# A change to a kernel

A Trainium2 kernel in raw Bass for eight cores. Each change is traced through the code before it is run; then its result is given, and at the end why.

## The inputs

From the reference program:

~~~python
D_MODEL = 1024
BATCH = 1
SEQ = 512
DEPTH = 1
N_META = 16
D_RNN = D_MODEL
N_RNN_BLOCKS = 4
RNN_BLOCK = D_RNN // N_RNN_BLOCKS
CONV_WIDTH = 4
LRU_C = 8.0
POOL_WINDOWS = (2, 4, 8, 16)
N_POOL_GROUPS = len(POOL_WINDOWS)
D_POOL = D_MODEL // 2
POOL_GROUP = D_POOL // N_POOL_GROUPS
N_BRANCH = 2
D_IN_PROJ = 2 * D_RNN + D_POOL + N_BRANCH * D_MODEL
PEER_HEADS = 8
PEER_NKEYS = 128
N_EXPERTS = PEER_NKEYS * PEER_NKEYS
PEER_DK = 256
PEER_HALF = PEER_DK // 2
PEER_TOPK = 16
PEER_TOKENS_PER_STEP = 256
ALPHA = (2.0 * DEPTH) ** 0.25
BETA = (8.0 * DEPTH) ** -0.25
LN_EPS = 1e-5
kernel_name = "hybrid_rglru_pool_peer_deepnorm"
_drawn_inputs = setup_inputs
def setup_inputs(seed: int = 0) -> dict:
    key = jax.random.key(seed)
    ks = jax.random.split(key, 26)
    f32 = jnp.float32
    nrm = lambda k, shape, scale: jax.random.normal(k, shape, f32) * scale
    L = DEPTH
    u_a = jax.random.uniform(ks[11], (L, D_RNN), f32, minval=0.9, maxval=0.999)
    a_base = u_a ** (1.0 / LRU_C)
    return {
        "x": nrm(ks[0], (BATCH, SEQ, D_MODEL), 1.0),
        "meta": nrm(ks[1], (N_META, D_MODEL), 1.0),
        "ln_in_g": 1.0 + nrm(ks[2], (D_MODEL,), 0.02),
        "ln_in_b": nrm(ks[3], (D_MODEL,), 0.02),
        "w_in": nrm(ks[4], (L, D_MODEL, D_IN_PROJ), D_MODEL ** -0.5),
        "conv_w": nrm(ks[5], (L, CONV_WIDTH, D_RNN), CONV_WIDTH ** -0.5),
        "conv_b": nrm(ks[6], (L, D_RNN), 0.01),
        "w_rg": nrm(ks[7], (L, N_RNN_BLOCKS, RNN_BLOCK, RNN_BLOCK), RNN_BLOCK ** -0.5),
        "b_rg": nrm(ks[8], (L, N_RNN_BLOCKS, RNN_BLOCK), 0.01),
        "w_ig": nrm(ks[9], (L, N_RNN_BLOCKS, RNN_BLOCK, RNN_BLOCK), RNN_BLOCK ** -0.5),
        "b_ig": nrm(ks[10], (L, N_RNN_BLOCKS, RNN_BLOCK), 0.01),
        "lru_L": jnp.log(a_base) - jnp.log1p(-a_base),
        "w_proj_a": nrm(ks[12], (L, D_RNN, D_MODEL), D_RNN ** -0.5),
        "pool_w": nrm(ks[13], (L, N_POOL_GROUPS, POOL_GROUP, POOL_GROUP), POOL_GROUP ** -0.5),
        "pool_scale": 1.0 + nrm(ks[14], (L, D_POOL), 0.02),
        "w_proj_b": nrm(ks[15], (L, D_POOL, D_MODEL), D_POOL ** -0.5),
        "w_out": nrm(ks[16], (L, D_MODEL, D_MODEL), BETA * D_MODEL ** -0.5),
        "ln1_g": 1.0 + nrm(ks[17], (L, D_MODEL), 0.02),
        "ln1_b": nrm(ks[18], (L, D_MODEL), 0.02),
        "w_q": nrm(ks[19], (L, D_MODEL, PEER_HEADS * PEER_DK), D_MODEL ** -0.5),
        "sub_keys": nrm(ks[20], (L, PEER_HEADS, 2, PEER_NKEYS, PEER_HALF), PEER_HALF ** -0.5),
        "expert_u": nrm(ks[21], (L, N_EXPERTS, D_MODEL), D_MODEL ** -0.5),
        "expert_v": nrm(ks[22], (L, N_EXPERTS, D_MODEL), BETA),
        "ln2_g": 1.0 + nrm(ks[23], (L, D_MODEL), 0.02),
        "ln2_b": nrm(ks[24], (L, D_MODEL), 0.02),
    }
def setup_inputs(seed=0):
    import zlib
    import numpy as np
    out = dict(_drawn_inputs(seed))
    spreads = {}
    factors = {'b_rg': 46.517, 'b_ig': 35.107, 'pool_scale': 3.332, 'ln2_g': 8.487, 'ln2_b': 8.286}
    for name, (base, spread) in spreads.items():
        noise = np.random.default_rng([zlib.crc32(name.encode()), seed]).standard_normal(out[name].shape)
        drawn = base * np.exp(spread * noise) if base else spread * noise
        out[name] = __import__('jax').numpy.asarray(drawn.astype(out[name].dtype))
    for name, factor in factors.items():
        out[name] = (out[name] * factor).astype(out[name].dtype)
    return out
~~~

## The kernel

This version passes the check below. Parts that the changes do not touch are left out, as marked.

~~~python
from contextlib import ExitStack
import concourse.bass as bass
from concourse import mybir
F32 = mybir.dt.float32
F32R = mybir.dt.float32r
U32 = mybir.dt.uint32
ALU = mybir.AluOpType
ACT = mybir.ActivationFunctionType
AX_X = mybir.AxisListType.X
CORES = 8
P = 128
D = 1024
HD = D // 2
META = 16
N = 512
OWN = N // CORES
SEQ = META + N
C = D // P
# ... lines 19 to 21 left out
PW = OWN + 16
HEADS = 8
KEYS = 128
TOPK = 16
ROUNDS = HEADS // 2
SLOTS = ROUNDS * TOPK
ALPHA = 2.0 ** 0.25
EPS = 1e-5
LRU_C = 8.0
NEG = -3.0e38
# ... lines 32 to 38 stand in the diff
CW, CB, BR, BI, LL, PSC, GIN, BIN, MASK = 0, 32, 40, 48, 56, 64, 68, 76, 84
RESETS = N // OWN - 1
NPAR = MASK + RESETS
RING = 16
BUFS = 8
PIECES = ((0,), (1,), (2, 3))
HEAD_COLS = 2 * P
# ... lines 46 to 56 stand in the diff
          + [("yb", k) for k in range(POOL_GROUPS)] + [("ya", k) for k in range(C)]
          + [(f"q{n}", k) for n in range(len(PIECES)) for k in range(len(PIECES[n]) * C // 2)])
POS = {name: i for i, name in enumerate(STREAM)}
CONSUMED = {}
for _name in STREAM:
    CONSUMED[_name] = 1 + sum((other[0] == "rnn") == (_name[0] == "rnn") for other in STREAM[:POS[_name]])
RNN = [("x", 0), ("x", 1), ("x", 2), ("x", 3), ("g", 0), ("x", 4), ("x", 5), ("g", 1), ("x", 6), ("x", 7),
       ("g", 2), ("g", 3)]
RNN_AT = {name: m for m, name in enumerate(RNN)}
class Steps:
    def __init__(self, eng, sem):
        self.eng, self.sem, self.n = eng, sem, 0
    def done(self, ins):
        ins.then_inc(self.sem, 1)
        self.n += 1
    def wait(self):
        self.eng.wait_ge(self.sem, self.n)
def layer(nc, xs_d, ln_d, par_d, ident_d, pair_d, sel_d, iota_d, poolw_d, wgr_d, wgl_d, wxp_d, wrnn_d,
# ... lines 75 to 81 left out
    def place(name, shape, dt, cursor=top):
        t = nc.alloc_sbuf_tensor_at(name, shape, dt, offset=cursor[0])
        cursor[0] += size(shape)
        assert cursor[0] <= nc.sbuf_usable_end, (name, cursor[0] - nc.sbuf_usable_end)
        return t
    ring = place("ring", [P, RING, D], F32)
    ident = place("ident", [P, P], F32)
    alpha_ident = place("alpha_ident", [P, P], F32)
    pair = place("pair", [P, P], F32)
    sel2 = place("sel2", [P, OWN], F32)
    iota = place("iota", [P, TOPK], F32)
# ... lines 93 to 102 stand in the diff
    htown = place("htown", [P, D], F32)
    ht32 = place("ht32", [P, C, PW], F32)
    gr = place("gr", [P, HD], F32)
    gelt = gr
    mgt = gr
    yat = place("yat", [P, C, OWN], F32)
    tha = place("tha", [P, HD], F32)
    thb = place("thb", [P, HD], F32)
# ... lines 111 to 116 left out
    ht_hi = place("ht_hi", [P, C, SEQ], F32R, r)
    ht_lo = place("ht_lo", [P, C, SEQ], F32R, r)
    whi = place("whi", [P, 2, D], F32R, r)
    wlo = place("wlo", [P, 2, D], F32R, r)
    xrp = place("xrp", [P, 2, CONV - 1 + SEQ], F32, r)
    xc_hi = place("xc_hi", [P, 4, SEQ], F32R, r)
    xc_lo = place("xc_lo", [P, 4, SEQ], F32R, r)
    at_x = [r[0]]
    X = place("X", [P, C, SEQ], F32, r)
    at_a = r[0]
    A = place("A", [P, 4, SEQ], F32, r)
    at_m = [r[0]]
    M = place("M", [P, 4, SEQ], F32, r)
    at_late = [r[0] + 2 * SEQ * 4]
    RT = place("RT", [P, 4, SEQ], F32, r)
    at_later = [r[0] + 2 * SEQ * 4]
    IT = place("IT", [P, 4, SEQ], F32, r)
    pooled = [place(f"pooled{g}", [P, C, OWN], F32, (at_late, at_later)[g // 2]) for g in range(POOL_GROUPS)]
    sums = place("sums", [P, 2, C, PW], F32, [at_a])
    assert 2 * C * PW <= 4 * SEQ and 2 * C * OWN <= 2 * SEQ
    htok = place("htok", [P, NT - 1, D], F32, at_x)
# ... lines 138 to 148 stand in the diff
    r_after_wo = r
    r = [region]
    h1dup = place("h1dup", [P, D], F32, r)
    junk = place("junk", [P, D], F32, r)
    h1t = place("h1t", [P, HD], F32, r)
    q = place("q", [P, D], F32, r)
    qt = place("qt", [P, D], F32, r)
    final = place("final", [P, HD], F32, r)
# ... lines 157 to 178 left out
    lnh = place("lnh", [P, 2, 2, HD], F32, r)
    keys = place("keys", [P, 2, D], F32, r)
    uv = place("uv", [P, BUFS, 2 * D], F32, r)
    with ExitStack() as ctx:
        ps = ctx.enter_context(nc.psum_tensor("ps", [P, 8, 512], F32))
        def sem(name):
            return ctx.enter_context(nc.semaphore(name))
        ring_in = [sem(f"ring_in{s}") for s in range(RING)]
        x_in = [sem(f"x_in{k}") for k in range(NT)]
        lnh_in, keys_in, wo_in, ident_in, par_in, const_in, pool_in = (
            sem(s) for s in ("lnh_in", "keys_in", "wo_in", "ident_in", "par_in", "const_in", "pool_in"))
        o_done, h1dup_in = sem("o_done"), sem("h1dup_in")
        alpha_ready = sem("alpha_ready")
        used = sem("used")
        rnn_hi, rnn_split = sem("rnn_hi"), sem("rnn_split")
# ... lines 194 to 201 stand in the diff
        x_done, x_evac, conv_done, xc_hi_done, xc_split = (
            sem(s) for s in ("x_done", "x_evac", "conv_done", "xc_hi_done", "xc_split"))
        ri_done, ri_evac, gi_done, a2_done, mm_done, mult_done, ya_ready = (
            sem(s) for s in ("ri_done", "ri_evac", "gi_done", "a2_done", "mm_done", "mult_done", "ya_ready"))
        pooled_ready, xp_ready, poolt_done, poolt_ready, mixt_done, mixt_ready = (
            sem(s) for s in ("pooled_ready", "xp_ready", "poolt_done", "poolt_ready", "mixt_done", "mixt_ready"))
        thb_ready, mrg_ready, mgt_done, mgt_act, mgt_dve = (
            sem(s) for s in ("thb_ready", "mrg_ready", "mgt_done", "mgt_act", "mgt_dve"))
        pst_ready, pst_done, nvar_ready, nsd_ready, h1_ready = (
            sem(s) for s in ("pst_ready", "pst_done", "nvar_ready", "nsd_ready", "h1_ready"))
        h1t_done, h1t_act, h1t_dve, q_done, q_ready, qt_done, qt_ready, s_ready = (
            sem(s) for s in ("h1t_done", "h1t_act", "h1t_dve", "q_done", "q_ready", "qt_done", "qt_ready", "s_ready"))
        idx_ready, ce_ready, cexp_done = sem("idx_ready"), sem("ce_ready"), sem("cexp_done")
        uv_in = [sem(f"uv_in{s}") for s in range(BUFS)]
        last_v_in = sem("last_v_in")
        z_ready, gz_ready, diag_ready, v_used = (
            sem(s) for s in ("z_ready", "gz_ready", "diag_ready", "v_used"))
# ... lines 219 to 224 stand in the diff
        Q_BANK, QT_BANK, S_BANK, F_BANK = (3, 0, 2), (4, 1, 3), (5, 6, 4), 7
        QUARTERS = HD // 2
        def ring_slot(name):
            return POS[name] % RING
        def ring_full(name):
            return ring_in[ring_slot(name)], 16 * (POS[name] // RING + 1)
        def multiplied(kind):
            return used, max(CONSUMED[name] for name in STREAM if name[0] == kind)
# ... lines 233 to 238 stand in the diff
            def source(name):
                kind, k = name
                rows = slice(k * P, (k + 1) * P)
                if kind == "rnn":
                    return wrnn_d[k]
                if kind == "xp":
                    return wxp_d[k]
                if kind[0] == "q":
                    return wq_d[k + sum(len(rounds) * C // 2 for rounds in PIECES[:int(kind[1])])]
                if kind in ("gla", "glb"):
                    return wgl_d["gla glb".split().index(kind), rows]
                return {"gr": wgr_d, "ya": wpa_d, "yb": wpb_d}[kind][rows]
            def stream(names):
                for name in names:
                    i = POS[name]
                    if i >= RING:
                        last = STREAM[i - RING]
                        sp.wait_ge(rnn_split if last[0] == "rnn" else used, CONSUMED[last])
                    sp.dma_start(ring[:, i % RING, :], source(name)).then_inc(ring_in[i % RING], 16)
            def rows_in(k):
                row, rows = TILES[k]
                sp.dma_start(tile_rows(k), xs_d[row:row + rows, :]).then_inc(x_in[k], 16)
            for k in range(3):
                rows_in(k)
            stream(STREAM[:6])
            rows_in(3)
            stream(STREAM[6:7])
            rows_in(4)
            stream(STREAM[7:POS[("xp", 0)]])
# ... lines 268 to 270 left out
            stream(STREAM[POS[("xp", 0)]:])
            sp.wait_ge(out_ready, 2)
            for half in range(2):
                sp.dma_start(out_d[:, half * HD:(half + 1) * HD], final[half * OWN:(half + 1) * OWN, :])\
# ... lines 275 to 277 left out
        def _(pool):
# ... lines 279 to 288 left out
            for copy in range(2):
                for half in range(2):
                    G.dma_start(h1dup[copy * OWN:(copy + 1) * OWN, half * HD:(half + 1) * HD],
                                h1[half * OWN:(half + 1) * OWN, :]).then_inc(h1dup_in, 16)
            for j in range(SLOTS):
# ... lines 294 to 303 left out
                else:
                    rows = uv_d.rearrange("e (h d) -> (e h) d", h=2)
                    for half, arrived in enumerate((uv_in[j % BUFS], last_v_in)):
                        G.indirect_dma_start(uv[:, j % BUFS, half * D:(half + 1) * D], None, rows,
# ... lines 308 to 310 left out
        def _(pe):
            mm = nc.tensor.matmul
            def three(out, lhi, llo, rhi, rlo, start, stop):
                mm(out, lhi, rhi, start=start, stop=False)
                mm(out, lhi, rlo, start=False, stop=False)
                return mm(out, llo, rhi, start=False, stop=stop)
            def halves(bank, stationary, tile, start, stop):
                for half in range(2):
                    last = mm(ps[half * OWN:(half + 1) * OWN, bank, :], stationary,
                              tile[:, half * HD:(half + 1) * HD], start=start, stop=stop)
                return last
            def own_product(kind, ks, bank, stationary, total):
                for k in ks:
                    pe.wait_ge(*ring_full((kind, k)))
                    halves(bank, stationary(k), ring[:, ring_slot((kind, k)), :], k == 0, k == total - 1)\
                        .then_inc(used, 1)
            def own_rows(k):
                return ht32[:, k, PW - OWN:PW]
            def logits_of(fill):
                for kind, k in logits(fill):
# ... lines 331 to 347 stand in the diff
                    if ready is not None:
                        pe.wait_ge(ready, b // per_bank + 1)
                    for j in range(b, min(b + per_bank, squares)):
                        out = ps[:, banks[j // per_bank], j % per_bank * P:(j % per_bank + 1) * P]
                        last = nc.tensor.transpose(out, src[:, at + j * P:at + (j + 1) * P], ident[:, :])
                    last.then_inc(done, 1)
            def keep_warm(times, bank):
                for _ in range(times):
                    nc.tensor.transpose(ps[:, bank, 0:P], ident[:, :], ident[:, :])
            def x_unit(c, half):
# ... lines 358 to 362 left out
                out = ps[:, X_BANK[u % 2], 0:cols.stop - cols.start]
                for k in range(C):
                    if u == 0 and k == C // 2:
                        pe.wait_ge(ht_split, 4)
                    w = slice(k * P, (k + 1) * P)
                    last = three(out, whi[:, m % 2, w], wlo[:, m % 2, w], ht_hi[:, k, cols], ht_lo[:, k, cols],
                                 k == 0, k == C - 1)
                last.then_inc(x_done, 1)
# ... lines 371 to 373 left out
            def gates_of(n):
# ... lines 375 to 377 left out
                for o in range(4):
                    for half in range(2):
# ... lines 380 to 382 left out
                        cols = SPAN[half]
                        for kc in range(2):
                            at = (o // 2) * 512 + kc * 256 + (o % 2) * P
                            x = (2 * n + kc) % 4
                            last = three(ps[:, RI_BANK[u % len(RI_BANK)], 0:cols.stop - cols.start],
                                         whi[:, m % 2, at:at + P], wlo[:, m % 2, at:at + P],
                                         xc_hi[:, x, cols], xc_lo[:, x, cols], kc == 0, kc == 1)
# ... lines 390 to 403 stand in the diff
            row_transposes(3)
            x_unit(1, 0)
            row_transposes(4)
            own_product("gr", range(6, C), GR_BANK, own_rows, C)
            logits_of(0)
            pe.wait_ge(ht_split, 2 * NT)
            x_unit(0, 1)
            x_unit(1, 1)
            pe.wait_ge(gr_ready, 1)
            square_transposes(GELT_BANK, gr, gelt_done)
# ... lines 414 to 418 left out
            for k in range(C):
# ... lines 420 to 422 left out
                for g in range(POOL_GROUPS):
                    if k == 0:
                        pe.wait_ge(pooled_ready, g + 1)
                    col = (k % 2) * HD + g * P
                    last = mm(ps[g % 2 * OWN:(g % 2 + 1) * OWN, XP_BANK, g // 2 * P:(g // 2 + 1) * P], pooled[g][:, k, :],
                              ring[:, ring_slot(name), col:col + P], start=k == 0 and g < 2, stop=k == C - 1 and g >= 2)
                if k % 2 == 1:
                    last.then_inc(used, 1)
# ... lines 431 to 438 left out
            for g in range(POOL_GROUPS):
                last = mm(ps[:, MIXT_BANK, g * OWN:(g + 1) * OWN], poolw[:, g, :], poolt[:, g, :],
                          start=True, stop=True)
            last.then_inc(mixt_done, 1)
# ... lines 443 to 450 left out
            own_product("yb", range(POOL_GROUPS), YB_BANK, lambda g: mixt[:, g, :], POOL_GROUPS)
            pe.wait_ge(alpha_ready, 1)
            pe.wait_ge(ri_evac, 4 * C)
            for k in range(C):
                half = k // (C // 2)
                mm(ps[half * OWN:(half + 1) * OWN, O_BANK, (k % 4) * P:(k % 4 + 1) * P],
                   own_rows(k), alpha_ident[:, :], start=k % 4 == 0, stop=False)
            def merged_out(j):
                return ps[:, MGT_BANK[j // 2], j % 2 * P:(j % 2 + 1) * P]
            for c in range(C):
                pe.wait_ge(ya_ready, c + 1)
                own_product("ya", range(c, c + 1), YA_BANK, lambda k: yat[:, k, :], C)
            pe.wait_ge(thb_ready, 1)
            for j in range(HD // P):
                mm(merged_out(j), thb[:, j * P:(j + 1) * P], ident[:, :], start=j % 2 == 0, stop=False)
            for b in range(2):
                pe.wait_ge(mrg_ready, b + 1)
                for j in (2 * b, 2 * b + 1):
                    last = mm(merged_out(j), tha[:, j * P:(j + 1) * P], ident[:, :], start=False, stop=j % 2 == 1)
                last.then_inc(mgt_done, 1)
# ... lines 471 to 479 left out
            for k in range(C):
                last = halves(O_BANK, merged_rows(k), wo[:, k, :], False, k == C - 1)
            last.then_inc(o_done, 1)
            keep_warm(WARM[1], S_BANK[0])
            pe.wait_ge(const_in, 48)
            pe.wait_ge(pst_ready, 1)
            mm(ps[:, PST_BANK[0], 0:2], pair[:, :], nstat[:, 0, 0:2], start=True, stop=True).then_inc(pst_done, 1)
            keep_warm(WARM[2], S_BANK[0])
            square_transposes(H1T_BANK, h1, h1t_done, ready=h1_ready)
            keep_warm(WARM[3], S_BANK[0])
# ... lines 490 to 492 left out
            for n, rounds in enumerate(PIECES):
                width, at = HEAD_COLS * len(rounds), HEAD_COLS * rounds[0]
                for k in range(C):
                    per = 2 // len(rounds)
                    name = (f"q{n}", k // per)
                    if k % per == 0:
                        pe.wait_ge(*ring_full(name))
                    for half in range(2):
                        col = (k % per) * 2 * width + half * width
                        last = mm(ps[half * OWN:(half + 1) * OWN, Q_BANK[n], 0:width], h1_rows(k),
                                  ring[:, ring_slot(name), col:col + width], start=k == 0, stop=k == C - 1)
                    if k % per == per - 1:
                        last.then_inc(used, 1)
# ... lines 506 to 509 left out
                for i, rd in enumerate(rounds):
                    for p in range(2):
                        for half in range(2):
                            key = (4 * half + 2 * (rd % 2) + p) * KEYS
                            query = (2 * rd + p) * P + half * OWN
                            last = mm(ps[half * OWN:(half + 1) * OWN, S_BANK[n], (2 * i + p) * KEYS:(2 * i + p + 1) * KEYS],
                                      qt[:, query:query + OWN], keys[:, rd // 2, key:key + KEYS], start=True, stop=True)
                last.then_inc(s_ready, 1)
            mm(ps[:, F_BANK, :], alpha_ident[:, :], h1[:, :], start=True, stop=False)
            for j in range(SLOTS):
# ... lines 520 to 522 left out
                halves(F_BANK, diag[:, j % 2, :], uv[:, j % BUFS, D:2 * D], False, j == SLOTS - 1).then_inc(v_used, 1)
                if SLOTS - 9 < j < SLOTS - 3:
                    keep_warm(WARM[4], X_BANK[0])
            pe.wait_ge(pst_ready, 2)
            mm(ps[:, PST_BANK[1], 0:2], pair[:, :], nstat[:, 1, 0:2], start=True, stop=True).then_inc(pst_done, 1)
        @block.scalar
        def _(act):
            S_ = nc.scalar
            ch = Steps(act, act_step)
            S_.dma_start(ident[:, :], ident_d).then_inc(ident_in, 16)
# ... lines 533 to 549 stand in the diff
                    act.wait_ge(*rnn_multiplied(m - 2))
                S_.activation(whi[:, m % 2, :], ring[:, ring_slot(("rnn", m)), :], ACT.Copy).then_inc(rnn_hi, 1)
# ... lines 552 to 560 stand in the diff
                act.wait_ge(x_done, u + 1)
                if c >= 2:
                    act.wait_ge(conv_done, c - 1)
                S_.activation(xrp[:, c % 2, CONV - 1 + cols.start:CONV - 1 + cols.stop],
                              ps[:, X_BANK[u % 2], 0:cols.stop - cols.start], ACT.Copy).then_inc(x_evac, 1)
# ... lines 566 to 593 stand in the diff
            ch.wait()
            S_.activation(lam[:, 1, :], lam[:, 0, :], ACT.Exp, scale=-1.0).then_inc(lam_e, 1)
            def xc_high(c):
                act.wait_ge(conv_done, c + 1)
                if c >= 4:
                    act.wait_ge(ri_done, 8 * ((c - 4) // 2) + 8)
                S_.activation(xc_hi[:, c % 4, :], X[:, c, :], ACT.Copy).then_inc(xc_hi_done, 1)
            def gates_out(n, outputs=range(4)):
# ... lines 602 to 604 left out
                for o in outputs:
                    for half in range(2):
# ... lines 607 to 610 left out
                        S_.activation((RT, IT)[o // 2][:, (2 * n + o % 2) % 4, cols],
                                      ps[:, RI_BANK[u % len(RI_BANK)], 0:cols.stop - cols.start], ACT.Tanh,
                                      bias=halfb[:, b:b + 1], scale=0.5).then_inc(ri_evac, 1)
            def decayed(c):
# ... lines 615 to 618 left out
                ch.done(S_.activation(A[:, c % 4, :], RT[:, c % 4, :], ACT.Exp, bias=four, scale=four))
            def decay_tanh(c):
                minus = lam[:, 10, c:c + 1]
                ch.done(S_.activation(M[:, c % 4, :], RT[:, c % 4, :], ACT.Tanh, bias=minus, scale=minus))
            def squared_decay(c):
                eight, rt = lam[:, 8, c:c + 1], RT[:, c % 4, :]
                ch.wait()
                S_.activation(rt, rt, ACT.Exp, bias=eight, scale=eight).then_inc(a2_done, 1)
# ... lines 627 to 630 left out
            def multiplier(c):
                act.wait_ge(mm_done, c + 1)
                S_.activation(M[:, c % 4, :], M[:, c % 4, :], ACT.Sqrt).then_inc(mult_done, 1)
            def mixed_out():
                act.wait_ge(mixt_done, 1)
                for g in range(POOL_GROUPS):
                    S_.activation(mixt[:, g, :], ps[:, MIXT_BANK, g * OWN:(g + 1) * OWN], ACT.Copy,
                                  scale=par[:, PSC + g:PSC + g + 1]).then_inc(mixt_ready, 1)
# ... lines 639 to 642 left out
            for b, bank in enumerate(GELT_BANK):
                act.wait_ge(gelt_done, b + 1)
                S_.activation(gelt[:, b * QUARTERS:(b + 1) * QUARTERS], ps[:, bank, 0:QUARTERS], ACT.Copy)\
# ... lines 646 to 661 left out
            S_.activation(xp[:, 0:QUARTERS], ps[:, XP_BANK, 0:QUARTERS], ACT.Copy).then_inc(xp_ready, 1)
            decay(1)
            act.wait_ge(poolt_done, 1)
            S_.activation(poolt[:, :, :].rearrange("p g t -> p (g t)"), ps[:, POOLT_BANK, 0:POOL_GROUPS * OWN],
                          ACT.Copy).then_inc(poolt_ready, 1)
# ... lines 667 to 682 left out
            ch.done(S_.activation(lam[:, 11, 1:2], lam[:, 11, 0:1], ACT.Tanh))
# ... lines 684 to 702 left out
            S_.activation(tha[:, :], ps[:, GLA_BANK, :], ACT.Tanh, scale=0.5).then_inc(th_ready, 1)
            act.wait_ge(*multiplied("glb"))
            S_.activation(thb[:, :], ps[:, GLB_BANK, :], ACT.Tanh, scale=0.5).then_inc(th_ready, 1)
            act.wait_ge(mgt_done, 1)
            S_.activation(mgt[:, 0:QUARTERS], ps[:, MGT_BANK[0], 0:QUARTERS], ACT.Copy, scale=0.5).then_inc(mgt_act, 1)
            def half_deviation(n):
                act.wait_ge(nvar_ready, n + 1)
                S_.activation(nstat[:, n, 7:8], nstat[:, n, 6:7], ACT.Sqrt).then_inc(nsd_ready, 1)
            half_deviation(0)
            act.wait_ge(h1t_done, 1)
            S_.activation(h1t[:, 0:QUARTERS], ps[:, H1T_BANK[0], 0:QUARTERS], ACT.Copy).then_inc(h1t_act, 1)
            for n, rounds in enumerate(PIECES):
                cols = slice(HEAD_COLS * rounds[0], HEAD_COLS * (rounds[-1] + 1))
                width = cols.stop - cols.start
                act.wait_ge(*multiplied(f"q{n}"))
                S_.activation(q[:, cols], ps[:, Q_BANK[n], 0:width], ACT.Copy).then_inc(q_ready, 1)
                act.wait_ge(qt_done, n + 1)
                S_.activation(qt[:, cols], ps[:, QT_BANK[n], 0:width], ACT.Copy).then_inc(qt_ready, 1)
            def weights_exp(rd):
                act.wait_ge(ce_ready, rd + 1)
                S_.activation(ce[:, rd, :], ce[:, rd, :], ACT.Exp).then_inc(cexp_done, 1)
            weights_exp(0)
            for j in range(SLOTS):
                if j in RETRIEVE_AT:
                    weights_exp(RETRIEVE_AT[j])
                act.wait_ge(z_ready, j + 1)
                S_.activation(gz[:, j:j + 1], z[:, j:j + 1], ACT.Gelu_apprx_tanh).then_inc(gz_ready, 1)
            half_deviation(1)
        @block.vector
# ... lines 732 to 801 stand in the diff
                ch.done(V.tensor_tensor(total[:, :, window - 1:], before[:, :, window - 1:],
                                        before[:, :, window - 1 - back:PW - back], ALU.add))
                ch.wait()
                V.scalar_tensor_tensor(pooled[g][:, :, :], total[:, :, PW - OWN:], 1.0 / window, own, ALU.mult,
                                       ALU.subtract).then_inc(pooled_ready, 1)
                before = total
            def lru_constants():
                dve.wait_ge(lam_e, 1)
                e, s, z2, p = lam[:, 1, :], lam[:, 3, :], lam[:, 4, :], lam[:, 5, :]
                ch.done(V.tensor_scalar(lam[:, 2, :], e, 2.0, None, ALU.add))
                ch.done(V.tensor_scalar(halfb[:, :], par[:, BR:BR + 2 * C], 0.5, None, ALU.mult))
# ... lines 813 to 815 left out
                ch.done(V.tensor_tensor(s, s, e, ALU.mult))
                ch.wait()
                ch.done(V.tensor_tensor(z2, s, s, ALU.mult))
                ch.wait()
                ch.done(V.tensor_scalar(p, z2, 1.0 / 17.0, None, ALU.mult))
                for k in (15, 13, 11, 9, 7, 5, 3):
                    ch.wait()
                    ch.done(V.scalar_tensor_tensor(p, p, 1.0 / k, z2, ALU.add, ALU.mult))
                ch.wait()
                ch.done(V.scalar_tensor_tensor(p, p, 1.0, s, ALU.add, ALU.mult))
                ch.done(V.tensor_scalar(lam[:, 6, :], par[:, LL:LL + C], 0.0, LRU_C, ALU.min, ALU.mult))
                ch.wait()
                ch.done(V.scalar_tensor_tensor(lam[:, 8, :], p, -2.0 * LRU_C, lam[:, 6, :], ALU.mult, ALU.add))
                ch.wait()
                ch.done(V.tensor_scalar(lam[:, 9, :], lam[:, 8, :], 0.5, None, ALU.mult))
                ch.done(V.tensor_scalar(lam[:, 10, :], lam[:, 8, :], -0.5, None, ALU.mult))
                ch.wait()
                dve.sem_inc(lam_ready, 1)
            cut = par[:, MASK:MASK + RESETS]
            def conv(c):
# ... lines 836 to 838 left out
                ch.done(V.tensor_tensor(halo, halo, cut.unsqueeze(2).to_broadcast([P, RESETS, CONV - 1]), ALU.mult))
                ch.wait()
                w = [par[:, CW + CONV * c + k:CW + CONV * c + k + 1] for k in range(CONV)]
                ch.done(V.tensor_scalar(y, x[:, CONV - 1:], w[CONV - 1], par[:, CB + c:CB + c + 1],
                                        ALU.mult, ALU.add))
                for k in range(CONV - 2, -1, -1):
                    ch.wait()
                    ins = V.scalar_tensor_tensor(y, x[:, k:k + SEQ], w[k], y, ALU.mult, ALU.add)
                    if k:
                        ch.done(ins)
                    else:
                        ins.then_inc(conv_done, 1)
            def xc_low(c):
                dve.wait_ge(xc_hi_done, c + 1)
                V.tensor_tensor(xc_lo[:, c % 4, :], X[:, c, :], xc_hi[:, c % 4, :].bitcast(F32), ALU.subtract)\
                    .then_inc(xc_split, 1)
            def gated_input(c):
                dve.wait_ge(ri_evac, 8 * (c // 2) + 4 + 2 * (c % 2) + 2)
                dve.wait_ge(xc_split, c + 1)
                V.scalar_tensor_tensor(X[:, c, :], IT[:, c % 4, :], 1.0, X[:, c, :], ALU.add, ALU.mult)\
                    .then_inc(gi_done, 1)
            def squared_multiplier(c):
                dve.wait_ge(a2_done, c + 1)
                starts = A[:, c % 4, 0:N].rearrange("p (m t) -> p m t", t=OWN)[:, 1:1 + RESETS, 0:1]
                ch.done(V.tensor_tensor(starts, starts, cut.unsqueeze(2), ALU.mult))
                V.scalar_tensor_tensor(M[:, c % 4, :], RT[:, c % 4, :], 1.0, M[:, c % 4, :], ALU.add, ALU.mult)\
                    .then_inc(mm_done, 1)
            def recurrence(c):
                dve.wait_ge(mult_done, c + 1)
                dve.wait_ge(gi_done, c + 1)
                ch.done(V.tensor_tensor(X[:, c, :], X[:, c, :], M[:, c % 4, :], ALU.mult))
                ch.wait()
                ch.done(V.tensor_tensor_scan(M[:, c % 4, :], A[:, c % 4, :], X[:, c, :], 0.0, ALU.mult, ALU.add))
# ... lines 872 to 874 left out
                V.scalar_tensor_tensor(yat[:, c, :], M[:, c % 4, SEQ - OWN:SEQ], 0.5, gelt[:, at:at + OWN], ALU.mult,
                                       ALU.mult)\
                    .then_inc(ya_ready, 1)
            dve.wait_ge(par_in, 16)
# ... lines 879 to 918 left out
            V.scalar_tensor_tensor(thb[:, :], thb[:, :], 1.0, ps[:, YB_BANK, :], ALU.add, ALU.mult).then_inc(thb_ready, 1)
# ... lines 920 to 925 left out
            V.tensor_scalar(mgt[:, QUARTERS:], ps[:, MGT_BANK[1], 0:QUARTERS], 0.5, None, ALU.mult).then_inc(mgt_dve, 1)
            def half_norm(n, row, bank, ready):
# ... lines 928 to 930 left out
                V.bn_aggr(st[:, 0:2], stats[:, n, 0:6]).then_inc(pst_ready, 1)
# ... lines 932 to 945 left out
                for half in range(2):
                    cols = slice(half * QUARTERS, (half + 1) * QUARTERS)
                    V.scalar_tensor_tensor(row[:, cols], row[:, cols], st[:, 8:9], lnh[:, n, 1, cols],
                                           ALU.mult, ALU.add).then_inc(ready, 1)
# ... lines 950 to 952 left out
            V.tensor_copy(h1t[:, QUARTERS:], ps[:, H1T_BANK[1], 0:QUARTERS]).then_inc(h1t_dve, 1)
            def decode(rd, at, bits):
# ... lines 955 to 982 left out
                V.scalar_tensor_tensor(idx[:, rd * TOPK + at + skip:rd * TOPK + at + 8], kk[:, 0, skip:], float(KEYS),
                                       kk[:, 1, skip:], ALU.mult, ALU.add).then_inc(idx_ready, 1)
# ... lines 985 to 988 left out
            def retrieve(rd):
# ... lines 990 to 1028 left out
                V.tensor_scalar(ce[:, rd, :], cv[:, :], cv[:, 0:1], None, ALU.subtract).then_inc(ce_ready, 1)
# ... lines 1030 to 1068 left out
def kernel(x, meta, ln_in_g, ln_in_b, w_in, conv_w, conv_b, w_rg, b_rg, w_ig, b_ig, lru_L,
# ... lines 1070 to 1081 left out
    def query_tiles(rounds):
        heads = np.asarray(w_q)[0].reshape(C, P, 2, ROUNDS, HEAD_COLS)[:, :, :, list(rounds)]
        per = 2 // len(rounds)
# ... lines 1085 to 1117 left out
    for core in range(CORES):
        rows = META + OWN * (core + 1)
# ... lines 1120 to 1133 left out
~~~

## The check

Each version is built for the chip and then run in the instruction-level simulator with its race detector on. The run must end, and the outputs must be finite and agree with the reference within bounds. A version can fail by a data race, a semaphore race, a deadlock, NaN or inf, wrong values, a read of memory that it has not written, or a refusal by the build. The simulator fills memory that was never written with NaN and refuses most reads of bytes that still belong to an earlier tile.

## Change 1, to the kernel above

~~~diff
--- before.py
+++ after.py
@@ -32,7 +32,7 @@
 TILES = ((SEQ - OWN, OWN), (0, P), (P, P), (2 * P, P), (3 * P, SEQ - OWN - 3 * P))
 NT = len(TILES)
 OWN_TILE = 0
-SPLIT_ORDER = (1, 2, 0, 3, 4)
+SPLIT_ORDER = ((1, 0), (2, 0), (1, 1), (2, 1), (0, 0), (0, 1), (3, 0), (3, 1), (4, 0), (4, 1))
 SPAN = (slice(0, 2 * P), slice(2 * P, SEQ))
 X_UNITS = [(0, 0), (1, 0), (0, 1), (1, 1)] + [(c, half) for c in range(2, C) for half in range(2)]
 X_AT = {unit: u for u, unit in enumerate(X_UNITS)}
@@ -46,11 +46,11 @@
 GLA_FILL = (2, 3, 5, C, C, C)
 GLB_FILL = (0, 0, 0, 4, 6, C)
 RETRIEVE_AT = {6 + TOPK * rd: rd + 1 for rd in range(ROUNDS - 1)}
-WARM = (16, 8, 16, 3, 8)
+WARM = (6, 8, 16, 3, 8)
 def logits(fill):
     return [(kind, k) for kind, ends in (("gla", GLA_FILL), ("glb", GLB_FILL))
             for k in range(ends[fill - 1] if fill else 0, ends[fill])]
-STREAM = ([("gr", 0), ("gr", 1), ("rnn", 0), ("gr", 2), ("rnn", 1)] + [("gr", k) for k in range(3, C)]
+STREAM = ([("gr", 0), ("rnn", 0), ("gr", 1), ("gr", 2), ("rnn", 1)] + [("gr", k) for k in range(3, C)]
           + logits(0) + logits(1) + [("rnn", m) for m in range(2, 5)] + [("xp", k) for k in range(C // 2)] + logits(2)
           + [("rnn", m) for m in range(5, 8)] + logits(3) + [("rnn", m) for m in range(8, 11)] + logits(4)
           + [("rnn", 11)] + logits(5)
@@ -93,10 +93,13 @@
     par = place("par", [P, NPAR], F32)
     halfb = place("halfb", [P, 2 * C], F32)
     lam = place("lam", [P, 12, C], F32)
-    stats = place("stats", [P, NT, 12], F32)
-    mv = place("mv", [P, NT, 2], F32)
-    veps = place("veps", [P, NT], F32)
+    stats = place("stats", [P, 2, 12], F32)
+    mv = place("mv", [P, 1, 2], F32)
+    veps = place("veps", [P, 1], F32)
     sdev = place("sdev", [P, NT], F32)
+    nmean = place("nmean", [P, NT], F32)
+    ssq = place("ssq", [P, NT], F32)
+    eps = place("eps", [P, 1], F32)
     rstd = place("rstd", [P, NT], F32)
     nstat = place("nstat", [P, 2, 10], F32)
     h1 = place("h1", [P, HD], F32)
@@ -138,11 +141,11 @@
     def tile_rows(t):
         rows = TILES[t][1]
         return htown[0:rows, :] if t == OWN_TILE else htok[0:rows, t - 1, :]
-    h32 = place("h32", [P, 2, C, P], F32, at_m)
+    scaled = place("scaled", [P, 2, D], F32, at_m)
     assert at_x[0] <= at_a and at_m[0] <= at_a + 8 * SEQ * 4
-    def transposed_rows(t):
-        rows = TILES[t][1]
-        return ht32[:, :, PW - OWN:PW] if t == OWN_TILE else h32[:, (t - 1) % 2, :, 0:rows]
+    gb = place("gb", [P, 2, D], F32, [at_a])
+    squares = place("squares", [P, D], F32, [at_a + 8 * SEQ * 4])
+    assert 2 * D <= 4 * SEQ
     r = [region]
     wo = place("wo", [P, C, D], F32, r)
     assert r[0] <= region + 2 * C * SEQ * 4
@@ -194,8 +197,9 @@
         dve_step, act_step = sem("dve_step"), sem("act_step")
         one_ready = sem("one_ready")
         var_ready, sd_ready, h_ready = sem("var_ready"), sem("sd_ready"), sem("h_ready")
-        tr_done, rows_act, rows_dve, ht_hi_done, ht_split = (
-            sem(s) for s in ("tr_done", "rows_act", "rows_dve", "ht_hi_done", "ht_split"))
+        tr_done, own_act, own_dve, ht_hi_done, ht_split = (
+            sem(s) for s in ("tr_done", "own_act", "own_dve", "ht_hi_done", "ht_split"))
+        gb_done, gb_ready, nmean_ready = sem("gb_done"), sem("gb_ready"), sem("nmean_ready")
         gr_ready, gelt_done, gelt_ready, th_ready = (
             sem(s) for s in ("gr_ready", "gelt_done", "gelt_ready", "th_ready"))
         lam_e, lam_ready = sem("lam_e"), sem("lam_ready")
@@ -219,6 +223,7 @@
         out_ready, out_stored = sem("out_ready"), sem("out_stored")
         X_BANK, RI_BANK = (0, 1), (2, 3, 4)
         TR_BANK = ((6, 7), (2, 3), (4, 5), (2, 3), (4, 5))
+        GB_BANK = (2, 3, 4, 5)
         GR_BANK, GELT_BANK, GLA_BANK, GLB_BANK = 7, (7, 5), 6, 7
         XP_BANK, POOLT_BANK, MIXT_BANK, YB_BANK, YA_BANK, O_BANK = 5, 5, 5, 5, 4, 3
         MGT_BANK, PST_BANK, H1T_BANK = (0, 1), (1, 2), (2, 0)
@@ -233,6 +238,11 @@
         def rnn_multiplied(m):
             kind, k = RNN[m]
             return (x_done, X_AT[(k, 1)] + 1) if kind == "x" else (ri_done, 8 * k + 8)
+        def token_rows(t, b):
+            rows = TILES[t][1]
+            if t == OWN_TILE:
+                return ht32[:, b * C // 2:(b + 1) * C // 2, PW - OWN:PW]
+            return ps[:, TR_BANK[t][b], :].rearrange("p (k w) -> p k w", w=P)[:, :, 0:rows]
         block = ctx.enter_context(nc.Block())
         @block.sync
         def _(sp):
@@ -331,17 +341,17 @@
                     own_product(kind, range(k, k + 1), GLA_BANK if kind == "gla" else GLB_BANK, own_rows, C)
             def row_transposes(t):
                 pe.wait_ge(h_ready, t + 1)
+                if t == 1:
+                    pe.wait_ge(gb_ready, len(GB_BANK))
                 if t >= 3:
-                    pe.wait_ge(rows_act, t - 1)
-                    pe.wait_ge(rows_dve, t - 1)
+                    pe.wait_ge(ht_split, SPLIT_ORDER.index((t - 2, 1)) + 1)
                 rows = TILES[t][1]
-                per = C // len(TR_BANK[t])
-                for b, bank in enumerate(TR_BANK[t]):
-                    for k in range(per):
-                        c = b * per + k
-                        w = 512 // per
-                        last = nc.tensor.transpose(ps[:, bank, k * w:k * w + rows],
-                                                   tile_rows(t)[:, c * P:(c + 1) * P], ident[0:rows, 0:rows])
+                source = htown[0:rows, :] if t == OWN_TILE else scaled[0:rows, t % 2, :]
+                for b in range(2):
+                    for k in range(C // 2):
+                        c = b * C // 2 + k
+                        last = nc.tensor.transpose(ps[:, TR_BANK[t][b], k * P:k * P + rows],
+                                                   source[:, c * P:(c + 1) * P], ident[0:rows, 0:rows])
                     last.then_inc(tr_done, 1)
             def square_transposes(banks, src, done, at=0, squares=HD // P, per_bank=2, ready=None):
                 for b in range(0, squares, per_bank):
@@ -390,14 +400,22 @@
                         last.then_inc(ri_done, 1)
             pe.wait_ge(ident_in, 16)
             keep_warm(WARM[0], X_BANK[0])
+            pe.wait_ge(par_in, 16)
+            for i, bank in enumerate(GB_BANK):
+                for k in range(C // 2):
+                    column = (GIN, BIN)[i // 2] + i % 2 * (C // 2) + k
+                    last = mm(ps[:, bank, k * P:(k + 1) * P], par[:, column:column + 1].to_broadcast([P, P]), ident[:, :],
+                              start=True, stop=True)
+                last.then_inc(gb_done, 1)
             row_transposes(OWN_TILE)
+            pe.wait_ge(own_act, 1)
+            pe.wait_ge(own_dve, 1)
+            own_product("gr", range(1), GR_BANK, own_rows, C)
             row_transposes(1)
-            pe.wait_ge(rows_act, OWN_TILE + 1)
-            pe.wait_ge(rows_dve, OWN_TILE + 1)
-            own_product("gr", range(2), GR_BANK, own_rows, C)
+            own_product("gr", range(1, 2), GR_BANK, own_rows, C)
             row_transposes(2)
             own_product("gr", range(2, 4), GR_BANK, own_rows, C)
-            pe.wait_ge(ht_split, 3)
+            pe.wait_ge(ht_split, 2)
             x_unit(0, 0)
             own_product("gr", range(4, 5), GR_BANK, own_rows, C)
             own_product("gr", range(5, 6), GR_BANK, own_rows, C)
@@ -533,17 +551,31 @@
             S_.dma_start(par[:, :], par_d).then_inc(par_in, 16)
             def deviation(t):
                 rows = TILES[t][1]
-                act.wait_ge(var_ready, t + 1)
+                act.wait_ge(var_ready, 1)
                 S_.activation(sdev[0:rows, t:t + 1], veps[0:rows, t:t + 1], ACT.Sqrt).then_inc(sd_ready, 1)
-            def transposed(t):
+            def row_mean(t):
                 rows = TILES[t][1]
-                if t >= 3:
-                    act.wait_ge(ht_split, 2 * (SPLIT_ORDER.index(t - 2) + 1))
-                act.wait_ge(tr_done, 2 * t + 1)
+                act.wait_ge(x_in[t], 16)
+                ch.wait()
+                S_.activation(squares[0:rows, :], tile_rows(t), ACT.Copy, scale=-1.0 / D, accum_out=nmean[0:rows, t:t + 1])\
+                    .then_inc(nmean_ready, 1)
+            def row_deviation(t):
+                rows = TILES[t][1]
+                act.wait_ge(nmean_ready, t)
+                ch.done(S_.activation(squares[0:rows, :], tile_rows(t), ACT.Square, bias=nmean[0:rows, t:t + 1],
+                                      accum_out=ssq[0:rows, t:t + 1]))
+                ch.wait()
+                S_.activation(sdev[0:rows, t:t + 1], ssq[0:rows, t:t + 1], ACT.Sqrt, bias=eps[0:rows, 0:1], scale=1.0 / D)\
+                    .then_inc(sd_ready, 1)
+            def gain_rows(i):
+                act.wait_ge(gb_done, i + 1)
+                S_.activation(gb[:, i // 2, i % 2 * HD:(i % 2 + 1) * HD], ps[:, GB_BANK[i], :], ACT.Copy).then_inc(gb_ready, 1)
+            def own_transposed():
+                act.wait_ge(tr_done, 1)
                 for c in range(C // 2):
-                    ins = S_.activation(transposed_rows(t)[:, c, :], ps[:, TR_BANK[t][0], c * P:c * P + rows],
+                    ins = S_.activation(ht32[:, c, PW - OWN:PW], ps[:, TR_BANK[OWN_TILE][0], c * P:c * P + OWN],
                                         ACT.Identity, bias=par[:, BIN + c:BIN + c + 1], scale=par[:, GIN + c:GIN + c + 1])
-                ins.then_inc(rows_act, 1)
+                ins.then_inc(own_act, 1)
             def weight_high(m):
                 act.wait_ge(*ring_full(("rnn", m)))
                 if m >= 2:
@@ -552,9 +584,11 @@
             def rows_high(t, parts=range(2)):
                 row, rows = TILES[t]
                 for b in parts:
-                    act.wait_ge((rows_act, rows_dve)[b], t + 1)
-                    chunks = slice(b * C // 2, (b + 1) * C // 2)
-                    S_.activation(ht_hi[:, chunks, row:row + rows], transposed_rows(t)[:, chunks, :], ACT.Copy)\
+                    if t == OWN_TILE:
+                        act.wait_ge((own_act, own_dve)[b], 1)
+                    else:
+                        act.wait_ge(tr_done, 2 * t + b + 1)
+                    S_.activation(ht_hi[:, b * C // 2:(b + 1) * C // 2, row:row + rows], token_rows(t, b), ACT.Copy)\
                         .then_inc(ht_hi_done, 1)
             def x_out(c, half):
                 u, cols = X_AT[(c, half)], SPAN[half]
@@ -566,28 +600,30 @@
             act.wait_ge(one_ready, 1)
             ch.done(S_.activation(lam[:, 11, 1:2], lam[:, 11, 0:1], ACT.Sqrt))
             act.wait_ge(par_in, 16)
+            gain_rows(0)
+            gain_rows(1)
             deviation(OWN_TILE)
-            deviation(1)
-            transposed(OWN_TILE)
-            transposed(1)
-            deviation(2)
-            rows_high(1, (0,))
+            row_mean(1)
+            gain_rows(2)
+            gain_rows(3)
+            row_deviation(1)
+            own_transposed()
+            row_mean(2)
+            row_deviation(2)
             weight_high(0)
-            rows_high(1, (1,))
-            transposed(2)
-            rows_high(2)
+            for b in range(2):
+                for t in (1, 2):
+                    rows_high(t, (b,))
             rows_high(OWN_TILE)
             weight_high(1)
-            deviation(3)
+            row_mean(3)
+            row_deviation(3)
             x_out(0, 0)
-            transposed(3)
-            deviation(4)
+            row_mean(4)
+            row_deviation(4)
             rows_high(3)
             x_out(1, 0)
-            transposed(4)
             rows_high(4)
-            S_.activation(ht32[:, :, 0:PW - OWN], transposed_rows(4)[:, :, TILES[4][1] - (PW - OWN):], ACT.Copy)\
-                .then_inc(rows_act, 1)
             act.wait_ge(*multiplied("gr"))
             S_.activation(gr[:, :], ps[:, GR_BANK, :], ACT.Gelu_apprx_tanh).then_inc(gr_ready, 1)
             ch.done(S_.activation(lam[:, 0, :], par[:, LL:LL + C], ACT.Abs))
@@ -732,70 +768,87 @@
         def _(dve):
             V = nc.vector
             ch = Steps(dve, dve_step)
+            V.memset(eps[:, :], EPS)
             V.memset(lam[:, 11, 0:1], 1.0).then_inc(one_ready, 1)
             ch.done(V.memset(xrp[:, :, 0:CONV - 1], 0.0))
             ch.wait()
-            def row_stats(t):
+            def row_rstd(t):
                 rows = TILES[t][1]
-                dve.wait_ge(x_in[t], 16)
-                for h in range(2):
-                    ch.done(V.bn_stats(stats[0:rows, t, 6 * h:6 * h + 6], tile_rows(t)[:, h * HD:(h + 1) * HD]))
-                ch.wait()
-                ch.done(V.bn_aggr(mv[0:rows, t, :], stats[0:rows, t, :]))
-                ch.wait()
-                V.tensor_scalar(veps[0:rows, t:t + 1], mv[0:rows, t, 1:2], EPS, None, ALU.add).then_inc(var_ready, 1)
-            def row_norm(t):
-                rows, row = TILES[t][1], tile_rows(t)
                 dve.wait_ge(sd_ready, t + 1)
                 ch.done(V.reciprocal(rstd[0:rows, t:t + 1], sdev[0:rows, t:t + 1]))
-                ch.wait()
-                V.tensor_scalar(row, row, mv[0:rows, t, 0:1], rstd[0:rows, t:t + 1], ALU.subtract, ALU.mult)\
+            def own_stats():
+                dve.wait_ge(x_in[OWN_TILE], 16)
+                for h in range(2):
+                    ch.done(V.bn_stats(stats[0:OWN, 0, 6 * h:6 * h + 6], htown[0:OWN, h * HD:(h + 1) * HD]))
+                ch.wait()
+                ch.done(V.bn_aggr(mv[0:OWN, 0, :], stats[0:OWN, 0, :]))
+                ch.wait()
+                V.tensor_scalar(veps[0:OWN, 0:1], mv[0:OWN, 0, 1:2], EPS, None, ALU.add).then_inc(var_ready, 1)
+            def own_norm():
+                row_rstd(OWN_TILE)
+                ch.wait()
+                V.tensor_scalar(htown[0:OWN, :], htown[0:OWN, :], mv[0:OWN, 0, 0:1], rstd[0:OWN, 0:1], ALU.subtract, ALU.mult)\
                     .then_inc(h_ready, 1)
+            def row_centred(t):
+                rows = TILES[t][1]
+                dve.wait_ge(nmean_ready, t)
+                dve.wait_ge(gb_ready, 2)
+                if t >= 3:
+                    dve.wait_ge(tr_done, 2 * (t - 2) + 2)
+                ch.done(V.scalar_tensor_tensor(scaled[0:rows, t % 2, :], tile_rows(t), nmean[0:rows, t:t + 1], gb[0:rows, 0, :],
+                                               ALU.add, ALU.mult))
+            def row_norm(t):
+                rows = TILES[t][1]
+                row_rstd(t)
+                dve.wait_ge(gb_ready, len(GB_BANK))
+                ch.wait()
+                V.scalar_tensor_tensor(scaled[0:rows, t % 2, :], scaled[0:rows, t % 2, :], rstd[0:rows, t:t + 1],
+                                       gb[0:rows, 1, :], ALU.mult, ALU.add).then_inc(h_ready, 1)
             def weight_low(m):
                 dve.wait_ge(rnn_hi, m + 1)
                 V.tensor_tensor(wlo[:, m % 2, :], ring[:, ring_slot(("rnn", m)), :], whi[:, m % 2, :].bitcast(F32),
                                 ALU.subtract).then_inc(rnn_split, 1)
-            def rows_low(t):
+            def rows_low(t, parts=range(2)):
                 row, rows = TILES[t]
-                for b in range(2):
-                    dve.wait_ge(ht_hi_done, 2 * SPLIT_ORDER.index(t) + b + 1)
+                for b in parts:
+                    dve.wait_ge(ht_hi_done, SPLIT_ORDER.index((t, b)) + 1)
                     chunks = slice(b * C // 2, (b + 1) * C // 2)
-                    V.tensor_tensor(ht_lo[:, chunks, row:row + rows], transposed_rows(t)[:, chunks, :],
+                    V.tensor_tensor(ht_lo[:, chunks, row:row + rows], token_rows(t, b),
                                     ht_hi[:, chunks, row:row + rows].bitcast(F32), ALU.subtract).then_inc(ht_split, 1)
-            def transposed(t):
-                rows = TILES[t][1]
-                dve.wait_ge(tr_done, 2 * t + 2)
+            def own_transposed():
+                dve.wait_ge(tr_done, 2)
                 for c in range(C // 2, C):
-                    ins = V.tensor_scalar(transposed_rows(t)[:, c, :],
-                                          ps[:, TR_BANK[t][1], (c - C // 2) * P:(c - C // 2) * P + rows],
+                    ins = V.tensor_scalar(ht32[:, c, PW - OWN:PW],
+                                          ps[:, TR_BANK[OWN_TILE][1], (c - C // 2) * P:(c - C // 2) * P + OWN],
                                           par[:, GIN + c:GIN + c + 1], par[:, BIN + c:BIN + c + 1], ALU.mult, ALU.add)
-                ins.then_inc(rows_dve, 1)
-            row_stats(OWN_TILE)
-            row_stats(1)
-            row_norm(OWN_TILE)
+                ins.then_inc(own_dve, 1)
+            own_stats()
+            own_norm()
+            row_centred(1)
+            dve.wait_ge(par_in, 16)
+            own_transposed()
             row_norm(1)
-            dve.wait_ge(par_in, 16)
-            transposed(OWN_TILE)
-            row_stats(2)
+            row_centred(2)
             row_norm(2)
-            transposed(1)
-            transposed(2)
-            rows_low(1)
             weight_low(0)
-            rows_low(2)
+            for b in range(2):
+                for t in (1, 2):
+                    rows_low(t, (b,))
             rows_low(OWN_TILE)
             weight_low(1)
-            row_stats(3)
+            row_centred(3)
             row_norm(3)
-            row_stats(4)
-            transposed(3)
+            row_centred(4)
             row_norm(4)
             rows_low(3)
-            transposed(4)
             rows_low(4)
+            for b in range(2):
+                ch.done(V.tensor_copy(ht32[:, b * C // 2:(b + 1) * C // 2, 0:PW - OWN],
+                                      token_rows(4, b)[:, :, TILES[4][1] - (PW - OWN):]))
+            ch.wait()
             dve.wait_ge(ident_in, 16)
             V.tensor_scalar(alpha_ident[:, :], ident[:, :], ALPHA, None, ALU.mult).then_inc(alpha_ready, 1)
-            dve.wait_ge(rows_act, NT + 1)
+            dve.wait_ge(own_act, 1)
             before, own = ht32, ht32[:, :, PW - OWN:]
             for g, window in enumerate(WINDOWS):
                 total, back = sums[:, g % 2, :, :], window // 2
~~~

### Trace

1. Hunks in order.
   - `SPLIT_ORDER` becomes ten (tile, half) pairs.
   - `WARM[0]` goes from 16 to 6, and `STREAM` swaps `("gr",1)` with `("rnn",0)`.
   - `stats`, `mv` and `veps` shrink; `nmean`, `ssq` and `eps` are new.
   - `h32` goes. `scaled` sits at `at_m`, `gb` at `at_a`, `squares` at `at_a + 8*SEQ*4`.
   - `rows_act` and `rows_dve` become `own_act` and `own_dve`; `gb_done`, `gb_ready` and `nmean_ready` are new.
   - `GB_BANK` = 2..5. `token_rows` gives PSUM views for tiles 1..4.
   - PE: gain/bias broadcast matmuls, new waits in `row_transposes`, reordered head.
   - ACT: `row_mean`, `row_deviation`, `gain_rows`, `own_transposed`; `rows_high` reads PSUM; its last copy into `ht32` goes.
   - DVE: centring and norm into `scaled`, `rows_low` from PSUM, and two `tensor_copy` from PSUM banks 4 and 5 into `ht32[:, :, 0:16]`.

2. Space and aliases. `gb` has 2048 floats per partition inside A's 4*528 = 2112. `scaled` has 2048 inside M's 2112. `squares` takes 1024 floats at the start of RT. `htok` ends at 4096 of X's 4224. These four do not meet. The persistent block shrinks: `stats` loses 36 floats, and the additions come to 11. `sums` shares A with `gb`, but DVE writes it after `row_norm(4)`, the last reader of `gb`, and after the `ch.wait()` behind the two copies, which covers that read. ACT's later writes to A and M follow `rows_high(4)`, whose wait `tr_done >= 10` needs `h_ready >= 5`, so both `gb` and `scaled` are finished with. Closed.

3. Gain rows. The stationary operand `par[:, column:column+1].to_broadcast([P, P])` against `ident` gives out[i,j] = par[j,column]. For i=0: columns 68..71 into bank 2. For i=3: 80..83 into bank 5. `gb[:, i // 2, ...]` then holds gain and bias in channel order. Each matmul has `start=True` on its own columns; the Trainium skill's PSUM page says that clears bits, not data, so the four squares survive. ACT reads after `gb_done`, and `row_transposes(1)` waits `gb_ready` 4 before reusing the banks. Tile 2 follows on the PE. Closed.

4. Is `eps` visible to ACT? `V.memset(eps[:, :], EPS)` has no increment, but the next DVE memset increments `one_ready`, which ACT waits for. The in-order VectorE queue puts the `eps` memset in front. The first use also comes after `var_ready >= 1`, many DVE instructions later, including completed `ch` steps. Closed.

5. Statistics. `row_mean(1)` writes −sum/1024 to `nmean`. `row_deviation(1)` waits `nmean_ready >= 1`, squares x+nmean, and takes sqrt(ssq/D + eps) after `ch.wait()`. `row_mean(2)` waits on `ch` before rewriting `squares`. `sd_ready` counts 1 for the own tile and 2..5 for tiles 1..4, matching `sd_ready, t + 1`. The DVE computes (x − mean)*gain, then *rstd + bias: the correct layer norm. `nmean_ready` also carries `x_in[t]`. Closed.

6. `scaled` slots are t % 2. t=3 rewrites slot 1 after `tr_done >= 4` (tile 1 transposed), and t=4 rewrites slot 0 after `tr_done >= 6`. Closed.

7. Split counts. ACT runs (1,0),(2,0),(1,1),(2,1), then own, 3 and 4, exactly `SPLIT_ORDER`. `row_transposes(3)` waits for index((1,1))+1 = 3, and tile 4 for 4. At those counts both ACT and DVE have left banks 2,3 and 4,5 respectively. `x_unit(0,0)` waits 2, then 4 at k=4: tiles 1 and 2 cover columns 0..255. DVE reads (1,0) in bank 2 while ACT may be on bank 4, so no two readers share a bank. Closed.

8. Does the head deadlock? PE sends `gb_done` before the own transposes. ACT needs `gb_done` 2, then `var_ready`. DVE `own_norm` needs `sd_ready` 1, and `row_centred(1)` needs `nmean_ready` 1 and `gb_ready` 2, both sent by ACT with no wait for DVE after `var_ready`. PE then needs `own_act` and `own_dve`, which need only `tr_done` 1 and 2. For tile 2, DVE reaches `row_norm(2)` before `weight_low(0)`, so `h_ready` 3 arrives. For tile 4, ACT issues `row_deviation(4)` before `rows_high(3)`. No cycle. Stream: `CONSUMED` counts only rnn against non-rnn, so the swap keeps the counts, and all moved names lie below RING. Closed.

9. Own tile banks. `own_product("gr", range(1))` writes bank 7, which DVE `own_transposed` reads; PE waits `own_dve` first. Closed.

10. The new PSUM reads at the end of the DVE prologue: `ch.done(V.tensor_copy(ht32[:, ...], token_rows(4, b)[:, :, TILES[4][1] - (PW - OWN):]))`. TILES[4] has 80 rows, so the slice is 64:80, the last 16 tokens before the own rows, correct in value. b=1 reads bank 5, columns k*128+64..79. Who writes bank 5 next? `square_transposes(GELT_BANK, gr, gelt_done)` with `GELT_BANK` = (7, 5): j=2,3 write `ps[:, 5, 0:256]`, overlapping columns 64..79 and 192..207.

11. What orders that write after the copy? PE waits `ht_split, 2 * NT` = 10. The tenth increment is on `rows_low(4)`'s b=1 subtraction, which stands before both copies; they increment only `dve_step`, which is waited on by DVE itself. PE then runs `x_unit(0, 1)` and `x_unit(1, 1)`, waits `gr_ready >= 1` and calls the transposes with `ready=None`, so there is no further wait inside.

12. Could `gr_ready` carry it? ACT's chain to it is `rows_high(4)` (waits `tr_done`), `multiplied("gr")` (PE's `used`), then the Gelu. None depends on the copies. `x_out(1, 0)` has c < 2, so it has no `conv_done` wait. The opening lines of `x_unit` are left out; its operands there are rnn weights 0 and 1 (split by DVE earlier) and X banks evacuated by ACT, neither of which follows the copies. `alpha_ready`, which does follow them, is waited for by PE only before the O_BANK products, much later.

13. In the old version this copy read `h32` in SBUF, so `ht_split` 10 ended all use of banks 4 and 5. Now it does not. Two long x units sit between, so the chip would usually win, yet no semaphore states the order. Bank 4 is next written by the gates, which need conv outputs from later DVE work; that one is ordered.

14. Weighing. Values, counts, aliases and progress all close. One pair stays open: DVE's read of bank 5 in the last `tensor_copy` against PE's transposes of `gr` into bank 5. Those are the same bytes and the same bank × quadrant, with no wait chain between them. The forecast is that the race detector reports a PSUM data race there; a pass would need a wait in `x_unit`'s unseen lines that follows the copy.

Verdict before the run: it fails with a data race (chance of passing: 14 in 100).

### Result

The version failed with a data race.

~~~text
PsumBankConflict: PSUM bank conflict (core 0): PE WRITE(ps) and the earlier DVE READ(ps) both use PSUM bank 5, partitions 0-31, and nothing orders them: the earlier instruction is DVE instruction #39 and engine PE is only synchronized with DVE instructions through #37.
Prior Instruction I-2414 : DVE TensorCopy out=[dt.float32@ht32_69_set+320:[[640, 128], [80, 4], [1, 16]]] in=[dt.float32@ps_set+2624:[[4096, 128], [128, 4], [1, 16]]]  update:S[dve_step]++1
Current Instruction I-759 :  PE Matmult out=[dt.float32@ps_set+2560:[[4096, 128], [1, 128]]] in=[dt.float32@ident_50_set:[[128, 128], [1, 128]], dt.float32@gr_70_set+256:[[512, 128], [1, 128]]] start_tensor_calc=True stop_tensor_calc=True is_transpose=True tile_size=(128, 128) tile_position=(0, 0) 
~~~

## Trying a fix

Steps 10 and 11 found it: DVE #39 is the b=1 `tensor_copy`, reading bank 5 at 2624; PE's write at 2560 is `square_transposes` with j=2. #37 is the tenth `ht_split` increment. PE needs a wait following #39; `alpha_ready` does, through `ch.wait()`.

~~~diff
--- before.py
+++ after.py
@@ -429,4 +429,5 @@
             x_unit(1, 1)
             pe.wait_ge(gr_ready, 1)
+            pe.wait_ge(alpha_ready, 1)
             square_transposes(GELT_BANK, gr, gelt_done)
             logits_of(1)
~~~

`alpha_ready` rises only after DVE's `ch.wait()` has seen both copies finish, so the wait orders the bank 5 transposes after them, and later bank 4 writes too. It cannot close a cycle: between the tenth `ht_split` increment and `alpha_ready`, DVE waits only on its own steps and `ident_in`. No count or space changes. What remains is a fault after this point that the stop hid, or wrong values from the new normalisation. Chance of passing: 90 in 100.

The patched version passed the check.

The run confirms that the order from the b=1 copy to the bank 5 `gelt` transposes was the one thing the check still lacked (the b=0 copy reads bank 4, which those transposes do not write); the patched version was not run on a chip. The patch cures the fault and keeps the whole change. It orders somewhat more than the fault needs: the bank 7 squares wait too, and PE also waits for the `alpha_ident` product. A `dve.sem_inc` on a new semaphore straight after `ch.wait()` would spare the wait for that product (not run).

## Why change 1 failed

By the Trainium skill's PSUM page, two engines that use one bank × quadrant need an order between them, reads included, and the check enforces it. Before the change this copy ran on ACT and read `h32` in SBUF, so it held no bank.

A chip has no such order either. An overlap raises `PSUM_COLLISION` and can corrupt the read; two x units make it unlikely (not run).

The trace in hindsight. The forecast was right. Steps 10 to 12 decided it.

Step 8 is false in "which need only `tr_done` 1 and 2". On DVE, `row_centred(1)` and `dve.wait_ge(par_in, 16)` stand ahead of `own_transposed()`, so `own_dve` also needs `nmean_ready` 1, `gb_ready` 2 and `par_in` 16. On ACT, `gain_rows(3)` and `row_deviation(1)` stand ahead. All are met, so its finding of no cycle holds.

Step 12 rested on `x_unit`'s left-out opening lines; the result settles that doubt. The pass of the patched version settles, in the simulator, the doubts over values, aliases and `eps`.

To carry over. When a change makes a late copy read a PSUM bank instead of an SBUF buffer, check that a chain of waits puts the next use of that bank × quadrant by another engine after the copy. An increment that stands before the copy, such as one by an earlier reader of the bank, does not.
